# A change to a kernel

A Trainium2 kernel in raw Bass. Each change is traced through the code before it is run; then its result is given, and at the end why.

## The inputs

From the reference program:

~~~python
D_MODEL = 1024
BATCH = 1
SEQ = 256
DEPTH = 2
N_MIXERS = 2
N_GDN_LAYERS = (DEPTH + 1) // 2
N_SB_LAYERS = DEPTH // 2
GDN_HEAD_DIM = 128
GDN_QK_HEADS = D_MODEL // 128
GDN_V_HEADS = 2 * GDN_QK_HEADS
GDN_KEY_DIM = GDN_QK_HEADS * GDN_HEAD_DIM
GDN_VAL_DIM = GDN_V_HEADS * GDN_HEAD_DIM
GDN_CONV_K = 4
GDN_CONV_DIM = 2 * GDN_KEY_DIM + GDN_VAL_DIM
GDN_IN_DIM = GDN_CONV_DIM + GDN_VAL_DIM + 2 * GDN_V_HEADS
GDN_CHUNK = 64
SB_HEAD_DIM = 128
SB_HEADS = D_MODEL // SB_HEAD_DIM
SB_DIM = SB_HEADS * SB_HEAD_DIM
SB_BLOCK = 128
FF_DIM = 7 * D_MODEL // 2
N_EXPERTS = 8
TOP_K = 2
DEEPNORM_ALPHA = (2.0 * DEPTH) ** 0.25
DEEPNORM_BETA = (8.0 * DEPTH) ** -0.25
LN_EPS = 1e-5
RMS_EPS = 1e-6
kernel_name = 'hybrid_gdn_stickbreak_moe_deepnorm'
~~~

The reference program's inputs, by name, type and shape:

~~~text
x: float32 [1, 256, 1024]
gdn_w_in: float32 [1, 1024, 6176]
gdn_conv_w: float32 [1, 4, 4096]
gdn_a_log: float32 [1, 16]
gdn_dt_bias: float32 [1, 16]
gdn_norm_w: float32 [1, 128]
gdn_w_out: float32 [1, 2048, 1024]
sb_w_in: float32 [1, 1024, 3072]
sb_w_out: float32 [1, 1024, 1024]
ffn_w_gate: float32 [1, 1024, 3584]
ffn_w_up: float32 [1, 1024, 3584]
ffn_w_down: float32 [1, 3584, 1024]
moe_router: float32 [1, 1024, 8]
moe_w_gate: float32 [1, 8, 1024, 3584]
moe_w_up: float32 [1, 8, 1024, 3584]
moe_w_down: float32 [1, 8, 3584, 1024]
ln_g: float32 [2, 2, 1024]
ln_b: float32 [2, 2, 1024]
~~~

## The kernel

This version passes the check below. Parts that the changes do not touch are left out, as marked.

~~~python
from contextlib import ExitStack
import concourse.bass as bass
from concourse import mybir
ALU = mybir.AluOpType
ACT = mybir.ActivationFunctionType
AX_X = mybir.AxisListType.X
F32 = mybir.dt.float32
F32R = mybir.dt.float32r
I32 = mybir.dt.int32
ds = bass.ds
P = 128
SEQ = 256
NT = SEQ // P
D = 1024
KD = D // P
# ... lines 16 to 34 left out
SCALE = float(P) ** -0.5
# ... lines 36 to 41 left out
FFN_UNITS = 6 * FC
# ... lines 43 to 45 left out
U_FFN = U_OUT + OUT_UNITS
U_SBIN = U_FFN + FFN_UNITS
# ... lines 48 to 54 left out
class Stages:
    def __init__(self, sem, names, lead=False):
        self.sem = sem
        self.names = list(names)
        self.lead = len(self.names) if lead else 0
        assert len(set(self.names)) == len(self.names)
    def after(self, name, turn=0):
        return turn * len(self.names) + self.names.index(name) + 1 + self.lead
def hybrid_trunk(nc, x, gdn_w_in, gdn_conv_w, gdn_a_log, gdn_dt_bias, gdn_norm_w, gdn_w_out,
                 sb_w_in, sb_w_out, ffn_w_gate, ffn_w_up, ffn_w_down,
                 moe_router, moe_w_gate, moe_w_up, moe_w_down, ln_g, ln_b, out):
    with ExitStack() as ctx:
        def sb(name, shape, dt=F32, where=ctx):
            return where.enter_context(nc.sbuf_tensor(name, shape, dt))
        def sem(name):
            return ctx.enter_context(nc.semaphore(name))
        raw = sb("raw", [P, RAW, UNIT])
        w_hi = sb("w_hi", [P, SPLIT, UNIT], F32R)
        w_lo = sb("w_lo", [P, SPLIT, UNIT], F32R)
        X = sb("X", [P, NT, D])
        cst = sb("cst", [P, 7 + len(LEVELS), P])
# ... lines 76 to 82 stand in the diff
        rwh = sb("rwh", [P, KD, NE], F32R)
        rwl = sb("rwl", [P, KD, NE], F32R)
        stats = sb("stats", [P, NT, 2, 6])
        mv = sb("mv", [P, NT, 2])
        sdev = sb("sdev", [P, NT, 1])
        rstd = sb("rstd", [P, NT, 1])
        warm = sb("warm", [P, 4, 1])
        ps = ctx.enter_context(nc.psum_tensor("ps", [P, 8, 512], F32))
# ... lines 91 to 122 left out
        def lanes(first, k):
            return [first[:, 0], first[:, 1], spare[:, k, 0], spare[:, k, 1]]
        Ec, ETc, Xc, Dc, DTc, Cc = (lanes(b, k) for k, b in enumerate((E_, ET, XB, DB, DTB, CB)))
# ... lines 126 to 134 left out
        baT = kT[0:32, 0, :]
        gdn.close()
        late = ctx
        lnrow = sb("lnrow", [P, 2, D], F32, late)
        xTh = sb("xTh", [P, KD, SEQ], F32R, late)
# ... lines 140 to 149 stand in the diff
        fd = ExitStack()
        hs0 = sb("hs0", [P, NT, 512], F32, fd)
        hTh0 = sb("hTh0", [P, NT, 4, P], F32R, fd)
        hTl0 = sb("hTl0", [P, NT, 4, P], F32R, fd)
        fd.close()
# ... lines 155 to 182 left out
        unit_used = sem("unit_used")
# ... lines 184 to 189 left out
        A_pe = Stages(sem("A_pe"), ["t1A", "t1B", "t2A", "t2B"])
        A_act = Stages(sem("A_act"), ["preA", "c0A", "preB", "z", "siluA", "c0B", "tokA", "siluB", "tokB"], True)
        A_dve = Stages(sem("A_dve"), [f"{j}{m}{c}" for c in "AB" for j in (2, 1, 0) for m in range(4)])
        S_pe = Stages(sem("S_pe"), ["cw", "baT", "ba", "gc", "gl", "kT0", "kT1", "kT2", "kT3", "qT0", "qT1", "qT2", "qT3"])
        S_act = Stages(sem("S_act"), ["bah", "eb", "ax", "ex", "ea", "ln", "sq", "sd",
                                      "qT0", "qT1", "qT2", "qT3", "eg", "kd"])
        S_dve = Stages(sem("S_dve"), ["bal", "cw", "baT", "ba", "xdt", "b1", "b2", "sp", "g", "sq", "rs", "rq",
                                      "kT0", "kT1", "kT2", "kT3", "beg"])
        S_pool = Stages(sem("S_pool"), ["qn", "kn"])
        inv = LEVELS[1:]
        ln = range(LANES)
        C_pool = Stages(sem("C_pool"), ["G.0", "MB.0", "G.2", "MB.2", "MB.1", "MB.3", "G.1", "G.3"]
                        + [f"C{b}.{c}" for b in LEVELS for c in ln] + ["vb", "zn", "kd.0", "kd.1"])
        C_pe = Stages(sem("C_pe"), [f"{n}.{c}" for n in ("kk", "df", "dT", "T1") for c in ln]
# ... lines 204 to 206 left out
        C_act = Stages(sem("C_act"), ["cq"] + [f"{n}.{c}" for n in ("e", "eT") for c in ln]
                       + [f"{n}{b}.{c}" for b in inv for n in ("x", "d") for c in ln if b < 64 or n != "d"]
                       + [f"{n}.{g}" for n in ("v0s", "Ss", "v1s", "sq1") for g in range(GROUPS)], True)
        C_dve = Stages(sem("C_dve"), ["ck"] + [f"{n}.{c}" for c in ln for n in ("L1", "L")]
# ... lines 211 to 213 left out
                       + [f"{n}.{g}" for n in ("o0", "r1", "r", "sq0", "ss0", "o1a", "o1") for g in range(GROUPS)], True)
        O_pe, O_act, O_dve, O_pool = (Stages(sem(n), s) for n, s in (
            ("O_pe", [f"t{c}" for c in range(8)]),
            ("O_act", ["sd"] + [f"h{c}" for c in range(8)]),
            ("O_dve", ["rs", "g0", "g1", "l0", "g2", "l1", "g3", "l2", "g4", "l3", "g5", "l4", "l5", "l6", "l7"]),
            ("O_pool", ["n", "z"])))
        ln_dve = [Stages(sem(f"ln_dve{k}"), [n for n in ("r0", "sa0", "sb0", "ag0", "r1", "rc0", "g0", "b0",
                                                         "sa1", "sb1", "ag1", "rc1", "g1", "b1") if n[0] != "r" or n[1] == "c" or k < 3])
                  for k in range(4)]
        ln_act = [Stages(sem(f"ln_act{k}"), ["sd0", "sd1"]) for k in range(4)]
        y_done = sem("y_done")
        names = ("t", "s", "hh", "h", "hl")
# ... lines 226 to 234 stand in the diff
                                      "df", "sm", "p1", "p2", "mask", "cm1", "cm2", "comb", "rk1", "rk2",
                                      "cnt", "ov", "z0", "z1", "z2"] + [f"pre{e}" for e in range(1, NE)]
                       + [n + str(q) for q in range(MAX_OVER)
                          for n in ("in", "im", "pr", "sr", "ad", "pg", "sg", "pi", "si")]
                       + ["rt", "gt", "no", "nc", "ni", "xl", "xa"])
        K_pe = Stages(sem("K_pe"), ["hi", "lo", "tr"])
        K_act = Stages(sem("K_act"), ["hi", "gt"])
        K_dve = Stages(sem("K_dve"), ["s0", "s1", "l7", "l0"])
        yh_done, yl_done, scattered, added = sem("yh_done"), sem("yl_done"), sem("scattered"), sem("added")
        def cols(w, half, c0):
            return w[half * 512:(half + 1) * 512, ds(c0, 512)].rearrange("(k p) n -> p k n", p=P)
        def rows(w, r0):
            return w[ds(r0, 256), :].rearrange("(k p) n -> p k n", p=P)
# ... lines 248 to 251 left out
        def units(j, turn=0):
            return j + 6 * turn + 1 + CREDIT
        block = ctx.enter_context(nc.Block())
        @block.sync
        def _(sp):
            def load(j, turn, src, k):
                sp.wait_ge(lo_done, units(j - RAW, turn))
                sp.dma_start(raw[:, j % RAW, :].rearrange("p (k n) -> p k n", k=k), src)\
                  .then_inc(raw_in[j % RAW], 16)
            for t in range(NT):
                sp.dma_start(X[:, t], x[0, t * P:(t + 1) * P, :]).then_inc(x_in[t], 16)
# ... lines 263 to 266 left out
            for u in range(OUT_UNITS):
                if u == 2:
                    sp.wait_ge(C_dve.sem, C_dve.after("o1.1", TURNS - 1))
# ... lines 270 to 296 left out
            sp.wait_ge(R_dve.sem, R_dve.after("ni"))
# ... lines 298 to 304 left out
            for t in range(NT):
                sp.wait_ge(ln_dve[3].sem, ln_dve[3].after(f"b{t}"))
                sp.dma_start(out[0, t * P:(t + 1) * P, :], X[:, t]).then_inc(out_done, 16)
            sp.wait_ge(out_done, 16 * NT)
        @block.gpsimd
        def _(pool):
            nc.gpsimd.memset(IDENT, 0.0).then_inc(cst_step, 1)
# ... lines 312 to 317 left out
            nc.gpsimd.memset(zeros[:].bitcast(F32), 0.0).then_inc(cst_step, 1)
# ... lines 319 to 349 left out
            pool.wait_ge(unit_used, units(A_UNITS - 1))
            with pool.Fori(0, TURNS) as i:
                def triangle(dst, mask, v, c):
                    nc.gpsimd.tensor_tensor(dst[c], mask.unsqueeze(1).broadcast_to([P, HPG, P]),
                                            v[:, c % 2, ds(8 * i + 4 * (c // 2), HPG)].unsqueeze(2)
                                            .broadcast_to([P, HPG, P]), ALU.mult).then_inc(C_pool.sem, 1)
# ... lines 356 to 364 left out
                for b in LEVELS:
                    for c in range(LANES):
# ... lines 367 to 373 left out
                        nc.gpsimd.tensor_tensor(Cc[c], Ec[c], LEVEL[b].unsqueeze(1).broadcast_to([P, HPG, P]),
                                                ALU.mult).then_inc(C_pool.sem, 1)
# ... lines 376 to 398 left out
        def _(act):
# ... lines 400 to 411 left out
            def hi(j, turn=0):
                act.wait_ge(raw_in[j % RAW], 16 * (turn + j // RAW + 1))
                act.wait_ge(unit_used, units(j - SPLIT, turn))
                nc.scalar.activation(unit_hi(j), raw[:, j % RAW, :], ACT.Copy).then_inc(hi_done, 1)
# ... lines 416 to 448 left out
            def by_token(c, i):
                act.wait_ge(A_pe.sem, A_pe.after("t2" + "AB"[c], i))
                nc.scalar.activation(tok[:, ds(i * 8 + 4 * c, 4), :, :],
                                     ps[:, 4 + 2 * c:6 + 2 * c, :].rearrange("p t (m d) -> p m t d", d=P),
                                     ACT.Copy).then_inc(A_act.sem, 1)
            def project(i, first=False):
# ... lines 455 to 467 left out
                act.wait_ge(unit_used, units(1, i))
                nc.scalar.activation(pre[:, 0], ps[:, 0:2, :], ACT.Copy).then_inc(A_act.sem, 1)
                hi(6, i)
                first_tap(0, i)
                act.wait_ge(unit_used, units(3, i))
                nc.scalar.activation(pre[:, 1], ps[:, 2:4, :], ACT.Copy).then_inc(A_act.sem, 1)
                hi(7, i)
                act.wait_ge(unit_used, units(5, i))
                nc.scalar.activation(zs[:, :, ds(i * 512, 512)], ps[:, 0:2, :], ACT.Silu).then_inc(A_act.sem, 1)
            project(0, True)
            act.wait_ge(S_dve.sem, S_dve.after("ba"))
            nc.scalar.activation(beta[:], ba[:, :, 0:VH], ACT.Exp, scale=-1.0).then_inc(S_act.sem, 1)
            act.wait_ge(S_dve.sem, S_dve.after("xdt"))
            nc.scalar.activation(axdt[:], xdt[:], ACT.Abs).then_inc(S_act.sem, 1)
            act.wait_ge(S_act.sem, S_act.after("ax"))
            nc.scalar.activation(axdt[:], axdt[:], ACT.Exp, scale=-1.0).then_inc(S_act.sem, 1)
            nc.scalar.activation(negA[:], negA[:], ACT.Exp).then_inc(S_act.sem, 1)
            act.wait_ge(S_act.sem, S_act.after("ex"))
            nc.scalar.activation(lsp[:], axdt[:], ACT.Ln, bias=1.0).then_inc(S_act.sem, 1)
# ... lines 487 to 496 left out
            nc.scalar.activation(rsn[:], ssq[:], ACT.Sqrt, bias=RMS_EPS).then_inc(S_act.sem, 1)
# ... lines 498 to 503 left out
            for q, bank in enumerate((3, 0, 1, 4)):
                act.wait_ge(S_pe.sem, S_pe.after(f"qT{q}"))
                nc.scalar.activation(tok[:, 2 * q:2 * q + 2].rearrange("p h t d -> p (h t d)"), ps[:, bank, :],
                                     ACT.Copy).then_inc(S_act.sem, 1)
            act.wait_ge(S_pe.sem, S_pe.after("gl"))
            nc.scalar.activation(eg1[:], ps[:, 2, 0:VH], ACT.Exp).then_inc(S_act.sem, 1)
            nc.scalar.activation(kdec[:], ps[:, 2, VH:2 * VH], ACT.Exp).then_inc(S_act.sem, 1)
            act.wait_ge(lo_done, units(A_UNITS - 1))
            act.wait_ge(S_act.sem, S_act.after("qT3"))
            with act.Fori(0, TURNS) as i:
# ... lines 514 to 516 left out
                for n, dst in (("df", Ec), ("dT", ETc)):
                    for c in range(LANES):
                        act.wait_ge(C_pe.sem, C_pe.after(f"{n}.{c}", i))
                        nc.scalar.activation(flat(dst[c]), ps[:, 4 + c, :], ACT.Exp).then_inc(C_act.sem, 1)
                for b in inv:
                    for c in range(LANES):
                        act.wait_ge(C_pe.sem, C_pe.after(f"X{b}.{c}", i))
                        nc.scalar.activation(flat(Xc[c]), ps[:, c, :], ACT.Copy).then_inc(C_act.sem, 1)
                    for c in range(LANES):
                        if b < 64:
                            act.wait_ge(C_pe.sem, C_pe.after(f"T{b}.{c}", i))
                            nc.scalar.activation(flat(Dc[c]), ps[:, 4 + c, :], ACT.Copy).then_inc(C_act.sem, 1)
                for n, dst, bank in (("v0", Xc, 0), ("S", Cc, 1)):
                    for grp in range(GROUPS):
                        act.wait_ge(C_pe.sem, C_pe.after(f"{n}.{grp}", i))
                        nc.scalar.activation(flat(dst[2 * grp]), ps[:, 2 * grp + bank, :], ACT.Copy).then_inc(C_act.sem, 1)
                for grp in range(GROUPS):
                    act.wait_ge(C_pe.sem, C_pe.after(f"v1.{grp}", i))
                    nc.scalar.activation(flat(Xc[2 * grp + 1]), ps[:, 2 * grp + 1, :], ACT.Copy).then_inc(C_act.sem, 1)
                for grp, scratch in enumerate((E_[:, 1], CB[:, 0])):
                    act.wait_ge(C_dve.sem, C_dve.after(f"o1.{grp}", i))
# ... lines 538 to 545 left out
            nc.scalar.activation(rsn[:], ssq[:], ACT.Sqrt, scale=1.0 / P, bias=RMS_EPS).then_inc(O_act.sem, 1)
# ... lines 547 to 556 left out
            def ffn(base, turn, S, done, tiles, g_bank, t_bank, hs, hTh):
                def silu(n, gate):
                    act.wait_ge(unit_used, gate)
                    act.wait_ge(S["t"], n + 1)
                    nc.scalar.activation(hs[:], ps[:, g_bank:g_bank + tiles, :], ACT.Silu).then_inc(S["s"], 1)
                def hidden(n):
                    act.wait_ge(S["t"], n + 2)
                    nc.scalar.activation(hTh[:].rearrange("p t m d -> p t (m d)"), ps[:, t_bank:t_bank + tiles, :],
                                         ACT.Copy).then_inc(S["hh"], 1)
# ... lines 566 to 568 left out
                hi(base + 4, turn)
                hi(base + 5, turn)
                hidden(done)
                with act.Fori(0, FC - 1) as c:
                    hi(base + 6, turn + c)
                    hi(base + 7, turn + c)
                    hi(base + 8, turn + c)
                    silu(done + c + 1, units(base + 5, turn + c))
                    hi(base + 9, turn + c)
                    hi(base + 10, turn + c)
                    hi(base + 11, turn + c)
                    hidden(done + c + 1)
                return turn + FC - 1
            act.wait_ge(ln_dve[0].sem, ln_dve[0].after("b1"))
            load_ln(1)
            end = ffn(U_FFN, 0, dense, 0, NT, 0, 2, hs0, hTh0)
            hi(U_FFN + 6, end)
            hi(U_FFN + 7, end)
# ... lines 587 to 613 stand in the diff
            act.wait_ge(ln_dve[2].sem, ln_dve[2].after("b1"))
            load_ln(3)
            act.wait_ge(R_dve.sem, R_dve.after("df"))
            nc.scalar.activation(rs["ex"][:], rs["df"][:], ACT.Exp).then_inc(R_act.sem, 1)
            nc.scalar.activation(Xh[:], X[:], ACT.Copy).then_inc(R_act.sem, 1)
            def gathered(r):
                act.wait_ge(K_pe.sem, K_pe.after("hi", r))
                nc.scalar.activation(xeh[:].rearrange("p k s -> p (k s)"), ps[:, 5:7, :].rearrange("p b n -> p (b n)"),
                                     ACT.Copy).then_inc(K_act.sem, 1)
            def slots(r):
                act.wait_ge(K_pe.sem, K_pe.after("tr", r))
                nc.scalar.activation(GTr[:], ps[:, 1, 0:SEQ], ACT.Copy).then_inc(K_act.sem, 1)
# ... lines 626 to 629 left out
            with act.Fori(0, n) as r:
# ... lines 631 to 633 left out
                act.wait_ge(unit_used, units(U_MOE + 5, end))
                nc.scalar.activation(Yh[:], ps[:, 2:4, :].rearrange("p b n -> p (b n)"), ACT.Copy).then_inc(yh_done, 1)
# ... lines 636 to 640 left out
        def _(pe):
            pe.sem_inc(unit_used, CREDIT)
# ... lines 643 to 655 left out
            def wide(j, turn, half, banks, xh, xl):
                pe.wait_ge(lo_done, units(j, turn))
                for t, bank in enumerate(banks):
                    last = wide_tile(j, half, bank, t, xh, xl)
                return last.then_inc(unit_used, 1)
            def wide_first(j, k, banks, xh, xl):
                for t, bank in enumerate(banks):
                    for half in range(2):
                        pe.wait_ge(xt_lo, 4 * k + 2 * t + half + 1)
                        if t == 0:
                            pe.wait_ge(lo_done, units(j + half))
                        last = wide_tile(j + half, half, bank, t, xh, xl)
                        if t == NT - 1:
                            last.then_inc(unit_used, 1)
            def deep(j, turn, banks, lhs, start, stop, final=False):
                pe.wait_ge(lo_done, units(j, turn))
# ... lines 672 to 680 left out
                return last.then_inc(unit_used, 1)
# ... lines 682 to 691 left out
            def to_channels(c, i):
                pe.wait_ge(A_act.sem, A_act.after("pre" + "AB"[c], i))
                pe.wait_ge(A_act.sem, A_act.after("tok" + "AB"[c], i - 1))
                for m in range(4):
                    for t in range(NT):
                        o = (m % 2) * SEQ + t * P
                        last = nc.tensor.transpose(ps[:, 4 + 2 * c + m // 2, o:o + P], pre[:, c, t, m * P:(m + 1) * P],
                                                   IDENT)
                last.then_inc(A_pe.sem, 1)
# ... lines 701 to 707 left out
            def project(i, first=False):
# ... lines 709 to 715 left out
                if first:
                    pe.wait_ge(small_in, SMALL)
                    nc.tensor.transpose(ps[:, 5, 0:P], cwr, IDENT).then_inc(S_pe.sem, 1)
# ... lines 719 to 769 left out
            with pe.Fori(0, TURNS) as i:
# ... lines 771 to 780 left out
                pe.wait_ge(C_dve.sem, C_dve.after("o1.1", i - 1))
# ... lines 782 to 821 left out
                for grp in range(GROUPS):
                    c0 = 2 * grp
                    pe.wait_ge(C_dve.sem, C_dve.after(f"u64.{c0}", i))
                    heads(c0, lambda h: DTc[c0][:, h, :], lambda h: tok[:, ds(16 + 8 * i + HPG * grp + h, 1), 0, :]
                          .rearrange("p a d -> p (a d)"))
                for grp in range(GROUPS):
                    c0 = 2 * grp
# ... lines 829 to 833 left out
                for grp in range(GROUPS):
                    c0 = 2 * grp
                    pe.wait_ge(C_dve.sem, C_dve.after(f"u64.{c0 + 1}", i))
# ... lines 837 to 839 left out
                for grp in range(GROUPS):
                    c0 = 2 * grp
                    pe.wait_ge(C_dve.sem, C_dve.after(f"r.{grp}", i))
                    heads(c0 + 1, lambda h: DTc[c0 + 1][:, h, :], lambda h: Cc[c0 + 1][:, h, :])
                for grp in range(GROUPS):
                    c0 = 2 * grp
                    pe.wait_ge(C_act.sem, C_act.after(f"v1s.{grp}", i))
                    heads(c0, lambda h: ETc[c0 + 1][:, h, :], lambda h: Xc[c0 + 1][:, h, :])
            pe.wait_ge(C_dve.sem, C_dve.after("o1.1", TURNS - 1))
# ... lines 849 to 867 left out
            def ffn(base, turn, S, done, xh, xl, hs, hTh, hTl, g_banks, u_banks, t_banks, y_banks, before_last=None):
                tiles = range(len(g_banks))
                def chunk(j, turn, n, down):
                    pe.wait_ge(S["s"], n + 1)
                    if len(tiles) == NT and not down:
                        wide_first(j, 1, g_banks, xh, xl)
                    else:
                        wide(j, turn, 0, g_banks, xh, xl)
                        wide(j + 1, turn, 1, g_banks, xh, xl)
                    pe.wait_ge(S["h"], n + 1)
                    if u_banks == t_banks:
                        pe.wait_ge(S["hl"], n + 1)
                    wide(j + 2, turn, 0, u_banks, xh, xl)
                    wide(j + 3, turn, 1, u_banks, xh, xl)
                    if down:
                        down_units(j + 4, turn, n)
                    pe.wait_ge(S["h"], n + 2)
                    pe.wait_ge(S["hl"], n + 1)
                    for t in tiles:
                        for m in range(4):
                            last = nc.tensor.transpose(ps[:, t_banks[t], m * P:(m + 1) * P], hs[:, t, m * P:(m + 1) * P],
                                                       IDENT)
                    last.then_inc(S["t"], 1)
                def down_units(j, turn, n, final=False):
                    pe.wait_ge(S["hl"], n + 1)
                    for half in range(2):
                        deep(j + half, turn, y_banks,
                             lambda t, k: (hTh[:, t, 2 * half + k, :], hTl[:, t, 2 * half + k, :]), False, False,
# ... lines 896 to 903 stand in the diff
                    before_last()
                down_units(base + 4, turn + FC - 1, done + FC, len(tiles) == NT)
            def normalized(k):
                return lambda t: (ln_dve[k].sem, ln_dve[k].after(f"b{t}"))
            transpose_x(4, normalized(0))
# ... lines 909 to 960 stand in the diff
            transpose_x(4, normalized(2))
            pe.wait_ge(R_dve.sem, R_dve.after("rwl"))
            for t in range(NT):
                pe.wait_ge(xt_lo, 12 + 2 * (t + 1))
                for k in range(KD):
                    last = split3(ps[:, 0, t * NE:(t + 1) * NE], xTh[:, k, t * P:(t + 1) * P], xTl[:, k, t * P:(t + 1) * P],
# ... lines 967 to 970 left out
            nc.tensor.matmul(ps[:, 1, 0:NE], LT, mask[:, 0, :], start=True, stop=True)
            nc.tensor.matmul(ps[:, 1, NE:2 * NE], LT, mask[:, 1, :], start=True, stop=False)
# ... lines 973 to 975 left out
            def gather(r):
                pe.wait_ge(K_dve.sem, K_dve.after("s1", r))
                for part, (src, banks) in enumerate(((Xh, (5, 6)), (Xl, (7, 0)))):
# ... lines 979 to 992 left out
            with pe.Fori(0, n) as r:
                pe.wait_ge(K_act.sem, K_act.after("gt", r))
                pe.wait_ge(K_dve.sem, K_dve.after("l0", r))
# ... lines 996 to 1001 left out
                pe.wait_ge(K_act.sem, K_act.after("hi", r + 1))
# ... lines 1003 to 1011 left out
        def _(dve):
# ... lines 1013 to 1019 left out
            def lo(j, turn=0):
                dve.wait_ge(hi_done, j + 6 * turn + 1)
                V.tensor_tensor(unit_lo(j), raw[:, j % RAW, :], unit_hi(j).bitcast(F32), ALU.subtract).then_inc(lo_done, 1)
# ... lines 1023 to 1028 left out
            def layer_norm(k, y_bank, y_unit, th=None, tl=None, bank=None):
                L, A = ln_dve[k], ln_act[k]
                def residual(t):
                    if y_bank is not None:
                        if t == 0:
                            dve.wait_ge(y_done, k + 1)
                        else:
                            dve.wait_ge(unit_used, units(y_unit))
                        V.scalar_tensor_tensor(out=X[:, t], in0=X[:, t], scalar=ALPHA,
                                               in1=ps[:, y_bank + 2 * t:y_bank + 2 * t + 2, :].rearrange("p b n -> p (b n)"),
                                               op0=ALU.mult, op1=ALU.add).then_inc(L.sem, 1)
# ... lines 1040 to 1046 left out
                def scaled(t):
                    dve.wait_ge(A.sem, A.after(f"sd{t}"))
                    V.reciprocal(rstd[:, t], sdev[:, t]).then_inc(L.sem, 1)
                    V.scalar_tensor_tensor(out=X[:, t], in0=X[:, t], scalar=mv[:, t, 0:1], in1=lnrow[:, 0, :],
                                           op0=ALU.subtract, op1=ALU.mult).then_inc(L.sem, 1)
                    dve.wait_ge(L.sem, L.after(f"g{t}"))
                    V.scalar_tensor_tensor(out=X[:, t], in0=X[:, t], scalar=rstd[:, t], in1=lnrow[:, 1, :],
                                           op0=ALU.mult, op1=ALU.add).then_inc(L.sem, 1)
# ... lines 1055 to 1073 left out
            def convolve(c, i):
                for j in (2, 1, 0):
                    for m in range(4):
# ... lines 1077 to 1079 left out
                        if s == 1:
                            dve.wait_ge(A_act.sem, A_act.after("c0" + "AB"[c], i))
# ... lines 1082 to 1114 left out
            dve.wait_ge(S_dve.sem, S_dve.after("sp"))
            V.scalar_tensor_tensor(out=g[:], in0=xdt[:], scalar=-1.0, in1=negA[:].unsqueeze(1).broadcast_to([P, NT, VH]),
                                   op0=ALU.mult, op1=ALU.mult).then_inc(S_dve.sem, 1)
# ... lines 1118 to 1128 left out
            V.tensor_scalar(rsn[:, 0:QK], rsn[:, 0:QK], SCALE, None, ALU.mult).then_inc(S_dve.sem, 1)
# ... lines 1130 to 1137 left out
            V.tensor_tensor(beg1[:], beta[:, 1, :], eg1[:], ALU.mult).then_inc(S_dve.sem, 1)
            dve.wait_ge(S_dve.sem, S_dve.after("kT3"))
            dve.wait_ge(A_act.sem, A_act.after("tokB", 3))
            with dve.Fori(0, TURNS) as i:
                dve.wait_ge(C_pe.sem, C_pe.after("PK.1", i - 1))
                V.tensor_copy(kTc[:], kT[:, ds(4 * i, 4), :]).then_inc(C_dve.sem, 1)
# ... lines 1144 to 1147 left out
                for c in range(LANES):
                    e4 = Ec[c].rearrange("p (q r) d -> p q r d", r=2)
                    dve.wait_ge(C_act.sem, C_act.after(f"e.{c}", i))
                    V.tensor_tensor(e4, e4, pairs(ps[:, c, 0:2 * P]), ALU.mult).then_inc(C_dve.sem, 1)
                    dve.wait_ge(C_dve.sem, C_dve.after(f"L1.{c}", i))
                    dve.wait_ge(C_pool.sem, C_pool.after(f"MB.{c}", i))
                    V.tensor_tensor(Ec[c], Ec[c], Dc[c], ALU.mult).then_inc(C_dve.sem, 1)
                for c in range(LANES):
                    t4 = ETc[c].rearrange("p (q r) d -> p q r d", r=2)
                    dve.wait_ge(C_act.sem, C_act.after(f"eT.{c}", i))
                    V.tensor_tensor(t4, t4, pairs(ps[:, c, 2 * P:4 * P]), ALU.mult).then_inc(C_dve.sem, 1)
                for c in range(LANES):
                    dve.wait_ge(C_pool.sem, C_pool.after(f"C1.{c}", i))
                    V.tensor_tensor(Dc[c], four(IDENT), Cc[c], ALU.subtract).then_inc(C_dve.sem, 1)
# ... lines 1162 to 1164 left out
                for b in inv:
# ... lines 1166 to 1168 left out
                    if b == 2:
                        for c in range(LANES):
                            dve.wait_ge(C_dve.sem, C_dve.after(f"A1.{c}", i))
                            V.tensor_tensor(ETc[c], ETc[c], four(LE), ALU.mult).then_inc(C_dve.sem, 1)
# ... lines 1173 to 1181 left out
                for grp in range(GROUPS):
                    r = Cc[2 * grp + 1]
                    dve.wait_ge(C_pe.sem, C_pe.after(f"PK.{grp}", i))
                    V.tensor_tensor(r, heads(4 + 2 * grp), per_head(beg1, grp), ALU.mult).then_inc(C_dve.sem, 1)
# ... lines 1186 to 1189 left out
                for grp, scratch in enumerate((E_[:, 0], DTB[:, 0])):
                    dve.wait_ge(C_dve.sem, C_dve.after(f"o0.{grp}", i))
                    V.tensor_tensor(scratch, o(grp, 0), o(grp, 0), ALU.mult).then_inc(C_dve.sem, 1)
                for grp, scratch in enumerate((E_[:, 0], DTB[:, 0])):
                    dve.wait_ge(C_dve.sem, C_dve.after(f"sq0.{grp}", i))
                    V.tensor_reduce(ssq[:, ds(8 * i + HPG * grp, HPG), 0], scratch, AX_X, ALU.add).then_inc(C_dve.sem, 1)
# ... lines 1196 to 1199 left out
                for grp in range(GROUPS):
                    dve.wait_ge(C_pe.sem, C_pe.after(f"AV.{grp}", i))
                    dve.wait_ge(C_dve.sem, C_dve.after(f"o1a.{grp}", i))
                    V.tensor_tensor(o(grp, 1), Cc[2 * grp + 1], heads(2 * grp), ALU.add).then_inc(C_dve.sem, 1)
# ... lines 1204 to 1227 left out
            def ffn(base, turn, S, done, tiles, u_bank, t_bank, hs, hTh, hTl):
                def hidden(n, up):
                    dve.wait_ge(unit_used, up)
                    dve.wait_ge(S["s"], n + 2)
                    V.tensor_tensor(hs[:], hs[:], ps[:, u_bank:u_bank + tiles, :], ALU.mult).then_inc(S["h"], 1)
# ... lines 1233 to 1236 left out
                lo(base + 2, turn)
                lo(base + 3, turn)
                hidden(done, units(base + 3, turn))
                lo(base + 4, turn)
                lo(base + 5, turn)
                hidden_lo(done)
                with dve.Fori(0, FC - 1) as c:
                    for j in (6, 7, 8, 9):
                        lo(base + j, turn + c)
                    hidden(done + c + 1, units(base + 7, turn + c))
                    lo(base + 10, turn + c)
                    lo(base + 11, turn + c)
                    hidden_lo(done + c + 1)
                return turn + FC - 1
            end = ffn(U_FFN, 0, dense, 0, NT, 2, 2, hs0, hTh0, hTl0)
# ... lines 1252 to 1277 stand in the diff
            layer_norm(2, 0, U_SBOUT + SBOUT_UNITS - 1, xTh, xTl, 4)
            def step(name, ins):
                ins.then_inc(R_dve.sem, 1)
                dve.wait_ge(R_dve.sem, R_dve.after(name))
            def experts(v):
                return v.broadcast_to([P, NT, NE])
            idx = iota[:, 0:NE].unsqueeze(1).broadcast_to([P, NT, NE])
            dve.wait_ge(R_pe.sem, R_pe.after("lg"))
            step("lg", V.tensor_copy(rt["lg"][:].rearrange("p t e -> p (t e)"), ps[:, 0, 0:NT * NE]))
            for lg, m, eq, ca, i_, oh, rest in (("lg", "m1", "eq1", "ca", "i1", "oh1", "l2"),
                                                ("l2", "m2", "eq2", "c2", "i2", "oh2", None)):
                step(m, V.tensor_reduce(rs[m][:], rt[lg][:], AX_X, ALU.max))
                step(eq, V.tensor_tensor(rt[eq][:], rt[lg][:], experts(rs[m][:]), ALU.is_ge))
                step(ca, V.scalar_tensor_tensor(out=rt[ca][:], in0=rt[eq][:], scalar=-99.0, in1=idx, op0=ALU.mult,
                                                op1=ALU.add))
                step(i_, V.tensor_reduce(rs[i_][:], rt[ca][:], AX_X, ALU.min))
                step(oh, V.tensor_tensor(rt[oh][:], rt[ca][:], experts(rs[i_][:]), ALU.is_equal))
# ... lines 1295 to 1340 left out
            def select(r):
                for t in range(NT):
                    V.tensor_scalar(G[:, t, :], iota[:], ranks[:, t, ds(r, 1)], None, ALU.is_equal).then_inc(K_dve.sem, 1)
            def gathered(r):
                dve.wait_ge(K_pe.sem, K_pe.after("lo", r))
# ... lines 1346 to 1383 left out
~~~

## The check

Each version is built for the chip and then run in the instruction-level simulator with its race detector on. The run must end, and the outputs must be finite and agree with the reference within bounds. A version can fail by a data race, a semaphore race, a deadlock, NaN or inf, wrong values, a read of memory that it has not written, or a refusal by the build. The simulator fills memory that was never written with NaN and refuses most reads of bytes that still belong to an earlier tile. The race detector takes semaphore waits and drains, with what follows from them, as order. Queue order serves between TensorE's matmuls and transposes, except in the row-tile case below; on another engine it does not order a compute instruction's write after an earlier compute instruction's read, whatever the distance. It also counts as data races, when nothing orders them, two engines on one PSUM bank and 32-partition quadrant, reads included; two matmuls from different row tiles of one tiling mode into one bank and quadrant; and two Pool instructions in which different Q7 cores both read or both write the same 16 partitions, the cores being counted from each operand's start partition. A wait on an engine's compute instruction covers its earlier compute instructions. Most reads of SBUF or PSUM bytes last written under another tensor's name are refused, padding included.

## Change 1, to the kernel above

~~~diff
--- before.py
+++ after.py
@@ -76,7 +76,7 @@
         IDENT, LE, GT, LT, NGE, ONES, NONES = (cst[:, i, :] for i in range(7))
         LEVEL = {b: cst[:, 7 + i, :] for i, b in enumerate(LEVELS)}
         iota = sb("iota", [P, P])
-        zeros = sb("zeros", [P, 512], F32R)
+        zeros = sb("zeros", [P, 256], F32R)
         bah = sb("bah", [P, KD, 32], F32R)
         bal = sb("bal", [P, KD, 32], F32R)
         rw = sb("rw", [P, KD, NE])
@@ -140,10 +140,9 @@
         xTl = sb("xTl", [P, KD, SEQ], F32R, late)
         fs = ExitStack()
         qkv = sb("qkv", [P, NT, 3 * D], F32, fs)
-        qTs = sb("qTs", [P, 4, SEQ], F32, fs)
-        kTs = sb("kTs", [P, 4, SEQ], F32, fs)
-        att = sb("att", [P, 4, 384], F32, fs)
-        spl = sb("spl", [P, 4, 384], F32, fs)
+        qTs = sb("qTs", [P, 2, 4, SEQ], F32, fs)
+        kTs = sb("kTs", [P, 2, 4, SEQ], F32, fs)
+        spl = sb("spl", [P, 2, 4, 384], F32, fs)
         aTh = sb("aTh", [P, SBH, SEQ], F32R, fs)
         aTl = sb("aTl", [P, SBH, SEQ], F32R, fs)
         fs.close()
@@ -226,9 +225,10 @@
         dense = {n: sem("dense_" + n) for n in names}
         moe = {n: sem("moe_" + n) for n in names}
         B_act = Stages(sem("B_act"), ["c0", "c1", "c2"], True)
-        T_pe = Stages(sem("T_pe"), ["q", "k", "z", "R", "o"])
-        T_act = Stages(sem("T_act"), ["q", "a", "e", "l", "p", "oh"])
-        T_dve = Stages(sem("T_dve"), ["k", "sp", "m0", "m1", "mn", "n0", "n1", "ol"])
+        T_pe = Stages(sem("T_pe"), ["qk0", "z0", "qk1", "z1", "R0", "R1", "o0", "o1"])
+        T_act = Stages(sem("T_act"), ["q0", "a0", "e0", "l0", "q1", "a1", "e1", "l1", "p0", "p1", "oh0", "oh1"])
+        T_dve = Stages(sem("T_dve"), ["k0", "k1", "sp0", "ma0", "mb0", "mn0", "sp1", "ma1", "mb1", "na0", "nb0", "mn1",
+                                      "na1", "nb1", "ol0", "ol1"])
         R_pe = Stages(sem("R_pe"), ["lg", "rk"])
         R_act = Stages(sem("R_act"), ["rwh", "ex", "xh"])
         R_dve = Stages(sem("R_dve"), ["rwl", "lg", "m1", "eq1", "ca", "i1", "oh1", "l2", "m2", "eq2", "c2", "i2", "oh2",
@@ -587,27 +587,52 @@
             layer_norm(1, xTh, 0)
             act.wait_ge(ln_dve[1].sem, ln_dve[1].after("b1"))
             load_ln(2)
-            with act.Fori(0, 2) as i:
-                for c, (bank, ahead) in enumerate(((4, (2, 3)), (6, (4,)), (0, (5, 6)))):
-                    for j in ahead:
-                        hi(U_SBIN + j, i)
-                    act.wait_ge(unit_used, units(U_SBIN + 2 * c + 1, i))
-                    nc.scalar.activation(qkv[:, :, ds(i * 1536 + c * 512, 512)], ps[:, bank:bank + 2, :], ACT.Copy)\
-                      .then_inc(B_act.sem, 1)
-                hi(U_SBIN + 7, i)
+            def chunk(c, bank, i):
+                act.wait_ge(unit_used, units(U_SBIN + 2 * c + 1, i))
+                nc.scalar.activation(qkv[:, :, i * 1536 + c * 512:i * 1536 + c * 512 + 512], ps[:, bank:bank + 2, :],
+                                     ACT.Copy).then_inc(B_act.sem, 1)
+            def queries(grp):
+                act.wait_ge(T_pe.sem, T_pe.after(f"qk{grp}"))
+                nc.scalar.activation(qTs[:, grp], ps[:, 4 * grp:4 * grp + 4, 0:SEQ], ACT.Copy, scale=SCALE)\
+                  .then_inc(T_act.sem, 1)
+            def exponential(grp):
+                act.wait_ge(T_pe.sem, T_pe.after(f"z{grp}"))
+                nc.scalar.activation(spl[:, grp], ps[:, 4 * grp:4 * grp + 4, 0:384], ACT.Abs).then_inc(T_act.sem, 1)
+                act.wait_ge(T_act.sem, T_act.after(f"a{grp}"))
+                nc.scalar.activation(spl[:, grp], spl[:, grp], ACT.Exp, scale=-1.0).then_inc(T_act.sem, 1)
+            def logarithm(grp):
+                act.wait_ge(T_act.sem, T_act.after(f"e{grp}"))
+                nc.scalar.activation(spl[:, grp], spl[:, grp], ACT.Ln, bias=1.0).then_inc(T_act.sem, 1)
+            for j in (2, 3):
+                hi(U_SBIN + j)
+            chunk(0, 4, 0)
+            hi(U_SBIN + 4)
+            chunk(1, 6, 0)
+            for j in (5, 6):
+                hi(U_SBIN + j)
+            chunk(2, 0, 0)
+            for j in (7, 8, 9):
+                hi(U_SBIN + j)
+            chunk(0, 4, 1)
+            queries(0)
+            hi(U_SBIN + 10)
+            chunk(1, 6, 1)
+            for j in (11, 12):
+                hi(U_SBIN + j)
+            exponential(0)
+            chunk(2, 4, 1)
+            hi(U_SBIN + 13)
+            logarithm(0)
+            queries(1)
+            exponential(1)
+            logarithm(1)
             for grp in range(2):
-                act.wait_ge(T_pe.sem, T_pe.after("q", grp))
-                nc.scalar.activation(qTs[:], ps[:, 0:4, 0:SEQ], ACT.Copy, scale=SCALE).then_inc(T_act.sem, 1)
-                act.wait_ge(T_pe.sem, T_pe.after("z", grp))
-                nc.scalar.activation(spl[:], ps[:, 0:4, 0:384], ACT.Abs).then_inc(T_act.sem, 1)
-                act.wait_ge(T_act.sem, T_act.after("a", grp))
-                nc.scalar.activation(spl[:], spl[:], ACT.Exp, scale=-1.0).then_inc(T_act.sem, 1)
-                act.wait_ge(T_act.sem, T_act.after("e", grp))
-                nc.scalar.activation(spl[:], spl[:], ACT.Ln, bias=1.0).then_inc(T_act.sem, 1)
-                act.wait_ge(T_dve.sem, T_dve.after("mn", grp))
-                nc.scalar.activation(att[:], att[:], ACT.Exp).then_inc(T_act.sem, 1)
-                act.wait_ge(T_pe.sem, T_pe.after("o", grp))
-                nc.scalar.activation(aTh[:, 4 * grp:4 * grp + 4, :], ps[:, 4:8, 0:SEQ], ACT.Copy).then_inc(T_act.sem, 1)
+                act.wait_ge(T_dve.sem, T_dve.after(f"mn{grp}"))
+                nc.scalar.activation(spl[:, grp], spl[:, grp], ACT.Exp).then_inc(T_act.sem, 1)
+            for grp in range(2):
+                act.wait_ge(T_pe.sem, T_pe.after(f"o{grp}"))
+                nc.scalar.activation(aTh[:, 4 * grp:4 * grp + 4, :], ps[:, 4 * grp:4 * grp + 4, 0:SEQ], ACT.Copy)\
+                  .then_inc(T_act.sem, 1)
             for u in range(SBOUT_UNITS):
                 hi(U_SBOUT + 2 + u)
             layer_norm(2, xTh, 4)
@@ -896,8 +921,9 @@
                              final and half == 1)
                 chunk(base, turn, done, False)
                 for bank in y_banks:
-                    for half in range(2):
-                        nc.tensor.matmul(ps[:, bank + half, :], zeros[:, 0:P], zeros[:], start=True, stop=True)
+                    for quarter in range(4):
+                        nc.tensor.matmul(ps[:, bank + quarter // 2, quarter % 2 * 256:quarter % 2 * 256 + 256],
+                                         zeros[:, 0:P], zeros[:], start=True, stop=True)
                 with pe.Fori(0, FC - 1) as c:
                     chunk(base + 4, turn + c, done + c + 1, True)
                 if before_last:
@@ -909,52 +935,63 @@
             ffn(U_FFN, 0, dense, 0, xTh, xTl, hs0, hTh0, hTl0, (0, 1), (2, 3), (2, 3), (4, 6))
             transpose_x(0, normalized(1))
             wide_first(U_SBIN, 2, (4, 5), xTh, xTl)
-            def sb_chunks(i, first):
-                for c, bank in enumerate((4, 6, 0)):
-                    if c >= first:
-                        pe.wait_ge(B_act.sem, B_act.after(f"c{c}", i - 1))
-                        wide(U_SBIN + 2 * c, i, 0, (bank, bank + 1), xTh, xTl)
-                        wide(U_SBIN + 2 * c + 1, i, 1, (bank, bank + 1), xTh, xTl)
-            sb_chunks(0, 1)
-            sb_chunks(1, 0)
-            pe.wait_ge(B_act.sem, B_act.after("c2", 1))
-            for grp in range(2):
-                for part, b0 in ((0, 0), (1, 4)):
-                    if grp and part:
-                        pe.wait_ge(T_act.sem, T_act.after("oh", 0))
-                        pe.wait_ge(T_dve.sem, T_dve.after("ol", 0))
-                    for h in range(4):
+            def chunk(c, bank, i):
+                wide(U_SBIN + 2 * c, i, 0, (bank, bank + 1), xTh, xTl)
+                wide(U_SBIN + 2 * c + 1, i, 1, (bank, bank + 1), xTh, xTl)
+            def to_channels(grp):
+                for h in range(4):
+                    for part in range(2):
                         for t in range(NT):
                             c = part * D + (4 * grp + h) * P
-                            last = nc.tensor.transpose(ps[:, b0 + h, t * P:(t + 1) * P], qkv[:, t, c:c + P], IDENT)
-                    last.then_inc(T_pe.sem, 1)
-                pe.wait_ge(T_act.sem, T_act.after("q", grp))
-                pe.wait_ge(T_dve.sem, T_dve.after("k", grp))
+                            o = part * SEQ + t * P
+                            last = nc.tensor.transpose(ps[:, 4 * grp + h, o:o + P], qkv[:, t, c:c + P], IDENT)
+                last.then_inc(T_pe.sem, 1)
+            def scores(grp):
+                pe.wait_ge(T_act.sem, T_act.after(f"q{grp}"))
+                pe.wait_ge(T_dve.sem, T_dve.after(f"k{grp}"))
                 for h in range(4):
-                    nc.tensor.matmul(ps[:, h, 0:SEQ], kTs[:, h, 0:P], qTs[:, h, :], start=True, stop=False,
+                    bank = 4 * grp + h
+                    nc.tensor.matmul(ps[:, bank, 0:SEQ], kTs[:, grp, h, 0:P], qTs[:, grp, h, :], start=True, stop=False,
                                      skip_group_check=True)
-                    last = nc.tensor.matmul(ps[:, h, SEQ:384], kTs[:, h, P:SEQ], qTs[:, h, P:SEQ], start=False, stop=False,
+                    last = nc.tensor.matmul(ps[:, bank, SEQ:384], kTs[:, grp, h, P:SEQ], qTs[:, grp, h, P:SEQ],
+                                            start=False, stop=False, skip_group_check=True)
+                last.then_inc(T_pe.sem, 1)
+            chunk(1, 6, 0)
+            chunk(2, 0, 0)
+            pe.wait_ge(B_act.sem, B_act.after("c0", 0))
+            chunk(0, 4, 1)
+            pe.wait_ge(B_act.sem, B_act.after("c2", 0))
+            to_channels(0)
+            chunk(1, 6, 1)
+            scores(0)
+            pe.wait_ge(B_act.sem, B_act.after("c0", 1))
+            chunk(2, 4, 1)
+            pe.wait_ge(B_act.sem, B_act.after("c2", 1))
+            to_channels(1)
+            scores(1)
+            for grp in range(2):
+                pe.wait_ge(T_dve.sem, T_dve.after(f"mb{grp}"))
+                for h in range(4):
+                    bank = 4 * grp + h
+                    nc.tensor.matmul(ps[:, bank, 0:SEQ], NGE, spl[:, grp, h, 0:SEQ], start=False, stop=False,
+                                     skip_group_check=True)
+                    nc.tensor.matmul(ps[:, bank, P:SEQ], NONES, spl[:, grp, h, SEQ:384], start=False, stop=False,
+                                     skip_group_check=True)
+                    last = nc.tensor.matmul(ps[:, bank, SEQ:384], NGE, spl[:, grp, h, SEQ:384], start=False, stop=True,
                                             skip_group_check=True)
                 last.then_inc(T_pe.sem, 1)
-                pe.wait_ge(T_dve.sem, T_dve.after("m1", grp))
-                for h in range(4):
-                    nc.tensor.matmul(ps[:, h, 0:SEQ], NGE, spl[:, h, 0:SEQ], start=False, stop=False, skip_group_check=True)
-                    nc.tensor.matmul(ps[:, h, P:SEQ], NONES, spl[:, h, SEQ:384], start=False, stop=False,
-                                     skip_group_check=True)
-                    last = nc.tensor.matmul(ps[:, h, SEQ:384], NGE, spl[:, h, SEQ:384], start=False, stop=True,
-                                            skip_group_check=True)
-                last.then_inc(T_pe.sem, 1)
-                pe.wait_ge(T_dve.sem, T_dve.after("n1", grp))
+            for grp in range(2):
+                pe.wait_ge(T_dve.sem, T_dve.after(f"nb{grp}"))
                 for h in range(4):
                     c = 2 * D + (4 * grp + h) * P
-                    nc.tensor.matmul(ps[:, 4 + h, 0:SEQ], qkv[:, 0, c:c + P], att[:, h, 0:SEQ], start=True, stop=False,
+                    bank = 4 * grp + h
+                    nc.tensor.matmul(ps[:, bank, 0:SEQ], qkv[:, 0, c:c + P], spl[:, grp, h, 0:SEQ], start=True, stop=False,
                                      skip_group_check=True)
-                    last = nc.tensor.matmul(ps[:, 4 + h, P:SEQ], qkv[:, 1, c:c + P], att[:, h, SEQ:384], start=False,
+                    last = nc.tensor.matmul(ps[:, bank, P:SEQ], qkv[:, 1, c:c + P], spl[:, grp, h, SEQ:384], start=False,
                                             stop=True, skip_group_check=True)
                 last.then_inc(T_pe.sem, 1)
-            pe.wait_ge(T_act.sem, T_act.after("oh", 1))
-            pe.wait_ge(T_dve.sem, T_dve.after("ol", 1))
             for u in range(SBOUT_UNITS):
+                pe.wait_ge(T_dve.sem, T_dve.after(f"ol{u // 2}"))
                 deep(U_SBOUT + u, 0, (0, 2), lambda t, k: (aTh[:, 2 * u + k, t * P:(t + 1) * P],
                                                            aTl[:, 2 * u + k, t * P:(t + 1) * P]),
                      u == 0, u == SBOUT_UNITS - 1, u == SBOUT_UNITS - 1)
@@ -1252,26 +1289,41 @@
             lo(U_FFN + 6, end)
             lo(U_FFN + 7, end)
             layer_norm(1, 4, U_FFN + FFN_UNITS - 1, xTh, xTl, 0)
-            with dve.Fori(0, 2) as i:
-                for j in range(2, 8):
-                    lo(U_SBIN + j, i)
+            for_diag = LT.unsqueeze(1).broadcast_to([P, 4, P])
+            def keys(grp):
+                dve.wait_ge(T_pe.sem, T_pe.after(f"qk{grp}"))
+                dve.wait_ge(T_act.sem, T_act.after(f"q{grp}"))
+                V.tensor_copy(kTs[:, grp], ps[:, 4 * grp:4 * grp + 4, SEQ:2 * SEQ]).then_inc(T_dve.sem, 1)
+            def masked(grp):
+                for w in (slice(0, P), slice(SEQ, 384)):
+                    V.tensor_tensor(spl[:, grp, :, w], spl[:, grp, :, w], for_diag, ALU.mult).then_inc(T_dve.sem, 1)
+            def softplus(grp):
+                dve.wait_ge(T_act.sem, T_act.after(f"l{grp}"))
+                V.scalar_tensor_tensor(out=spl[:, grp], in0=ps[:, 4 * grp:4 * grp + 4, 0:384], scalar=0.0, in1=spl[:, grp],
+                                       op0=ALU.max, op1=ALU.add).then_inc(T_dve.sem, 1)
+                dve.wait_ge(T_dve.sem, T_dve.after(f"sp{grp}"))
+                masked(grp)
+            def exponent(grp):
+                dve.wait_ge(T_pe.sem, T_pe.after(f"R{grp}"))
+                V.tensor_scalar(spl[:, grp], ps[:, 4 * grp:4 * grp + 4, 0:384], 0.0, None, ALU.min).then_inc(T_dve.sem, 1)
+            def weights(grp):
+                dve.wait_ge(T_act.sem, T_act.after(f"p{grp}"))
+                masked(grp)
+            for j in range(2, 10):
+                lo(U_SBIN + j)
+            keys(0)
+            for j in range(10, 14):
+                lo(U_SBIN + j)
+            keys(1)
+            softplus(0)
+            exponent(0)
+            softplus(1)
+            weights(0)
+            exponent(1)
+            weights(1)
             for grp in range(2):
-                for_diag = LT.unsqueeze(1).broadcast_to([P, 4, P])
-                dve.wait_ge(T_pe.sem, T_pe.after("k", grp))
-                V.tensor_copy(kTs[:], ps[:, 4:8, 0:SEQ]).then_inc(T_dve.sem, 1)
-                dve.wait_ge(T_act.sem, T_act.after("l", grp))
-                V.scalar_tensor_tensor(out=spl[:], in0=ps[:, 0:4, 0:384], scalar=0.0, in1=spl[:], op0=ALU.max, op1=ALU.add)\
-                 .then_inc(T_dve.sem, 1)
-                dve.wait_ge(T_dve.sem, T_dve.after("sp", grp))
-                for w in (slice(0, P), slice(SEQ, 384)):
-                    V.tensor_tensor(spl[:, :, w], spl[:, :, w], for_diag, ALU.mult).then_inc(T_dve.sem, 1)
-                dve.wait_ge(T_pe.sem, T_pe.after("R", grp))
-                V.tensor_scalar(att[:], ps[:, 0:4, 0:384], 0.0, None, ALU.min).then_inc(T_dve.sem, 1)
-                dve.wait_ge(T_act.sem, T_act.after("p", grp))
-                for w in (slice(0, P), slice(SEQ, 384)):
-                    V.tensor_tensor(att[:, :, w], att[:, :, w], for_diag, ALU.mult).then_inc(T_dve.sem, 1)
-                dve.wait_ge(T_act.sem, T_act.after("oh", grp))
-                V.tensor_tensor(aTl[:, 4 * grp:4 * grp + 4, :], ps[:, 4:8, 0:SEQ],
+                dve.wait_ge(T_act.sem, T_act.after(f"oh{grp}"))
+                V.tensor_tensor(aTl[:, 4 * grp:4 * grp + 4, :], ps[:, 4 * grp:4 * grp + 4, 0:SEQ],
                                 aTh[:, 4 * grp:4 * grp + 4, :].bitcast(F32), ALU.subtract).then_inc(T_dve.sem, 1)
             for u in range(SBOUT_UNITS):
                 lo(U_SBOUT + 2 + u)
~~~

### Trace

1. Hunks, in order.
- H1: `zeros` shrinks to [P, 256].
- H2: `qTs`, `kTs`, `spl` gain a group axis; `att` is dropped.
- H3: new stage names on `T_pe`, `T_act`, `T_dve`.
- H4 (ScalarE): loop unrolled; `chunk`, `queries`, `exponential`, `logarithm` interleaved; banks 4·grp..4·grp+3.
- H5 (TensorE): zeroing matmuls in four 256-column quarters.
- H6 (TensorE): chunk order, `to_channels`, `scores`, R, o; chunk (2,1) goes to banks 4,5; `ol{u // 2}` waits.
- H7 (VectorE): `keys`, `softplus`, `exponent`, `weights`, `ol`.

2. Space, in KiB per partition. The old `fs` tensors that the change touches were qTs 4, kTs 4, att 6, spl 6, total 20. The new ones are 8 + 8 + 12 = 28, and `zeros` saves 1, a growth of 7. Other allocations are left out, so the total cannot be formed. Each group slice of `qTs`, `kTs`, `spl` is written under its own name first (`queries`, `keys`, the Abs), so no stale read arises.

3. H1/H5. The moving operand is 256 wide and the output is 256 columns in `bank + quarter // 2`. The second quarter's `start=True` clears the bank's bits. The Trainium skill (PSUM — Partial Sum Buffer) states that this clears bits, not data, and a later matmul overwrites where the bit is clear. Columns 0:256 hold zero with bits clear, so the first `deep` matmul overwrites there and adds onto zero in 256:512. Both give the same sum. Any other use of `zeros`, apart from its printed memset, would lie in left-out lines.

4. Stage names against issue order. TensorE increments qk0, z0, qk1, z1, R0, R1, o0, o1. ScalarE increments q0, a0, e0, l0, q1, a1, e1, l1, p0, p1, oh0, oh1. VectorE increments k0, k1, sp0, ma0, mb0, mn0, sp1, ma1, mb1, na0, nb0, mn1, na1, nb1, ol0, ol1. All three match their lists. `B_act` order is c0, c1, c2, c0, c1, c2; with lead 3, c0@0=4, c2@0=6, c0@1=7, c1@1=8, c2@1=9.

5. Unit indices. `units(j, turn) = j + 6*turn + 1 + CREDIT`. The old calls covered offsets 2..7 at turn 0 and 8..13 at turn 1. The new calls cover 2..13 at turn 0, the same counts. In `hi`, the wait `16 * (turn + j // RAW + 1)` and slot `j % RAW` agree between (j, 1) and (j+6, 0) when RAW is 6. The passing `ffn` uses `hi(base + 6, turn + c)` after `hi(base + 4, turn)`, which fits that value. The definition of RAW is left out.

6. Deadlock? TensorE units run 0,1 | 2,3 | 4,5 | 6,7 | qk0 | 8,9 | z0 | 10,11 | qk1 | z1. ScalarE issues hi 7,8,9, waits unit 7 used, then `queries(0)`. `hi(9)` needs unit 9−SPLIT used before qk0. That holds for SPLIT ≥ 2, and the passing loop also issued 8,9 before its c0 copy.
VectorE does lo 2..9, then `keys(0)`, which needs q0; q0 needs only qk0, after unit 7. ScalarE's hi 10 needs unit 10−SPLIT, at most 9, fed by lo 9. Then it waits unit 9, and hi 11, 12 need units 11−SPLIT and 12−SPLIT. Unit 10 comes after z0, which needs k0 and q0, both reachable, and lo 10, which follows k0.
`exponential(0)` needs z0. Unit 11 needs lo 11, from hi 11, already issued. `keys(1)` follows lo 13, and hi 13 is issued before `queries(1)`. `softplus(0)` needs l0, issued before q1. No cycle is found.

7. Bank reuse by projection chunks.
- Chunk (0,1) on banks 4,5 waits c0@0.
- `to_channels(0)` on banks 0–3 waits c2@0, which covers the read of banks 0,1 and all turn-0 `qkv` writes. It also covers c1@0 for chunk (1,1) on banks 6,7.
- Chunk (2,1) on 4,5 waits c0@1.
- `to_channels(1)` on 4–7 waits c2@1, covering c1@1.

While TensorE writes 6,7, `queries(0)` and `keys(0)` read 0–3. While it writes 4,5, the Abs reads 0–3. These are separate banks, and every reuse has its wait.

8. Is the data ready for the early `to_channels(0)`? It reads `qkv` columns 0:512 (queries, heads 0–3) and `D`..`D`+512 = 1024:1536 (keys). Turn 0 writes columns 0:512, 512:1024 and 1024:1536. Both ranges are written by c2@0. Group 1 reads 512:1024 and 1536:2048, the latter written by c0@1. Values lie in 2048:3072, written by c1@1 and c2@1, which TensorE has waited on. ScalarE's c0@1 write, overlapping in time with the group 0 transposes, touches other columns.

9. Two engines on one bank.
- `keys` waits `q{grp}`, so the VectorE read follows the ScalarE read.
- `scores` waits q and k before overwriting.
- The Abs waits z; `softplus` waits l, which covers a.
- R waits mb, covering sp, and sp followed l.
- `exponent` waits R.
- o waits nb, covering mn.
- The `aTh` copy waits o; `aTl` waits oh.

No two accesses to a bank can overlap.

10. `spl` replaces `att`. `exponent` overwrites `spl[:, grp]`, which R reads; its wait on R closes that, and R followed mb, so the earlier VectorE accesses are ordered too. ScalarE's Exp waits mn. `weights` waits p, and its two masked writes are disjoint. The Abs for group 1 writes a fresh slice. Nothing reads softplus values after R.

11. Accumulation bits. In `scores`, `start=True` on 0:256 clears the bank. The matmul on 256:384 then overwrites the key transpose left there. R adds onto both ranges, and no other start reaches banks 0–3 in between, since chunk (2,1) moved to 4,5. The o matmul starts afresh on 0:256 and adds on 128:256. Each transpose fills a separate 128-column range. The arithmetic equals the old version's.

12. Removed waits on oh/ol of group 1. `deep` writes y banks (0, 2), that is 0–3. Units u=0,1 wait ol0, which followed oh0, so both readers of banks 0–3 are done. They read heads 2u+k = 0..3. Units u=2,3 wait ol1 and read heads 4..7. With 8 heads and two per unit, SBOUT_UNITS is 4, so `ol{u // 2}` exists. Meanwhile oh1 and ol1 read banks 4–7 only. The later `transpose_x(4, ...)` follows the ol1 wait on TensorE. ScalarE's hi for SBOUT units comes after oh1, and offsets 12, 13 supply u=0,1.

13. Is `to_channels(0)` ordered after earlier readers of banks 2,3? Those are the layer-norm transposes' copies. `wide_first(U_SBIN, 2, ...)` waits `xt_lo` up to 12, the last low half of that layer. The `xt_lo` increments are in left-out lines.

14. Weighing. No fault follows from the printed lines. The riskiest access is `to_channels(0)` issued before turn 1 is projected, closed by `pe.wait_ge(B_act.sem, B_act.after("c2", 0))` and the column layout in step 8. What stays open is the 7 KiB growth, just after `zeros` was trimmed, and the unseen constants. The version should pass.

Verdict before the run: it passes the check (chance of passing: 72 in 100).

### Result

The version passed the check.

## Why change 1 passed

A near version failed with a data race:

~~~text
PsumBankConflict: PSUM bank conflict (core 0): Activation READ(ps) and the earlier DVE READ(ps) both use PSUM bank 0, partitions 0-31, and nothing orders them: the earlier instruction is DVE instruction #443 and engine Activation is only synchronized with DVE instructions through #440.
Prior Instruction I-6065 : DVE TensorCopy wait:S[T_pe]>=1 out=[dt.float32@kTs_set:[[2048, 128], [1, 1024]]] in=[dt.float32@ps_set+256:[[4096, 128], [512, 4], [1, 256]]]  update:S[T_dve]++1
[cut]
~~~

From that version to this one:

~~~diff
--- before.py
+++ after.py
@@ -1293,4 +1293,5 @@
             def keys(grp):
                 dve.wait_ge(T_pe.sem, T_pe.after(f"qk{grp}"))
+                dve.wait_ge(T_act.sem, T_act.after(f"q{grp}"))
                 V.tensor_copy(kTs[:, grp], ps[:, 4 * grp:4 * grp + 4, SEQ:2 * SEQ]).then_inc(T_dve.sem, 1)
             def masked(grp):
~~~

The change packs a head's queries and keys into one PSUM bank. `to_channels` writes at `o = part * SEQ + t * P`, so columns 0:256 hold queries and 256:512 hold keys. In the earlier kernel the readers were `ps[:, 0:4, 0:SEQ]` on ScalarE and `ps[:, 4:8, 0:SEQ]` on VectorE, and separate banks protected them. Now the single increment `qk{grp}` makes the same four banks ready for both.

The deciding rule is in the check and in the Trainium skill (PSUM — Partial Sum Buffer): two engines may not use one bank and quadrant at once, reads and disjoint columns included. The message agrees.

The line that keeps it right is in `keys`: `dve.wait_ge(T_act.sem, T_act.after(f"q{grp}"))`. Without it, I-6065, the `kTs` copy at `ps_set+256`, shows only `T_pe>=1`, which is `qk0`. It conflicts on bank 0 with an Activation read that the printed part of the message does not name. By the code that read is `queries(0)`: ScalarE's earlier reads of bank 0 end with the `c2` copy of turn 0, which `to_channels(0)` waits for, and the next one, the Abs, waits for `z0`, which follows `k0`.

`scores` then waits for both `q{grp}` and `k{grp}` before overwriting those banks. Behaviour on the chip: not run.

The trace in hindsight. Step 9 decided it: "`keys` waits `q{grp}`" is the line the near version lacked. Step 14 ranked the early `to_channels(0)` as riskiest; the near run exposes the shared-bank read instead.

Several steps rested on left-out lines:
- Step 5 inferred RAW as 6.
- Step 6 assumed SPLIT ≥ 2.
- Step 12 inferred SBOUT_UNITS as 4 and took offsets 12, 13 as the first output units.
- Step 13 relied on unseen `xt_lo` increments.
- Steps 2 and 3 could not see the space total or other uses of `zeros`.

The pass settles, for the build and the simulator, that the space fits, no deadlock occurs and the narrower `zeros` suffices. It does not show the constants' values.

To carry over. When a change moves two results into different columns of one PSUM bank and ScalarE and VectorE each evacuate one, check that one reader waits on the other's increment. A common wait on the TensorE producer does not order the two reads.
